# A change to a kernel

A Trainium2 kernel in Tile. Each change is traced through the code before it is run; then its result is given, and at the end why.

## The inputs

From the reference program:

~~~python
D_MODEL = 1024
BATCH = 1
SEQ = 1024
DEPTH = 1
GRID_W = 64
CTX_LEN = 256
HEAD_DIM = 64
N_Q_HEADS = 8
N_KV_HEADS = 2
GROUP = N_Q_HEADS // N_KV_HEADS
WINDOW = 128
BLOCK = 128
ROPE_THETA = 10000.0
N_FOURIER_GROUPS = 4
FOURIER_GROUP_CH = 128
FOURIER_W = N_FOURIER_GROUPS * FOURIER_GROUP_CH
Q_W = N_Q_HEADS * HEAD_DIM
KV_W = N_KV_HEADS * HEAD_DIM
IN_W = Q_W + 2 * KV_W + FOURIER_W + 2 * D_MODEL
D_FF = 2816
CONV_WIDTH = 3
EPS = 1e-6
NEG = -1e30
kernel_name = "hybrid_swa_fnet_convffn_dit_block"
_drawn_inputs = setup_inputs
def setup_inputs(seed: int = 0) -> dict:
    key = jax.random.key(seed)
    ks = jax.random.split(key, 19)
    f32 = jnp.float32
    D = D_MODEL
    def nrm(k, shape, s):
        return jax.random.normal(k, shape, f32) * s
    return {
        'x': nrm(ks[0], (BATCH, SEQ, D), 1.0),
        'c': nrm(ks[1], (BATCH, D), 1.0),
        'ctx': nrm(ks[2], (BATCH, CTX_LEN, D), 1.0),
        'c_ctx': nrm(ks[3], (D,), 1.0),
        'w_mod': nrm(ks[4], (DEPTH, D, 6 * D), 0.5 * D ** -0.5),
        'b_mod': nrm(ks[5], (DEPTH, 6 * D), 0.01),
        'g_pre1': 1.0 + nrm(ks[6], (DEPTH, D), 0.05),
        'g_post1': 1.0 + nrm(ks[7], (DEPTH, D), 0.05),
        'g_pre2': 1.0 + nrm(ks[8], (DEPTH, D), 0.05),
        'g_post2': 1.0 + nrm(ks[9], (DEPTH, D), 0.05),
        'w_in': nrm(ks[10], (DEPTH, D, IN_W), D ** -0.5),
        'sink': nrm(ks[11], (DEPTH, N_Q_HEADS), 0.5),
        'w_pa': nrm(ks[12], (DEPTH, Q_W, D), Q_W ** -0.5),
        'w_pf': nrm(ks[13], (DEPTH, FOURIER_W, D), FOURIER_W ** -0.5),
        'w_out': nrm(ks[14], (DEPTH, D, D), D ** -0.5),
        'w_up': nrm(ks[15], (DEPTH, D, 2 * D_FF), D ** -0.5),
        'conv_w': nrm(ks[16], (DEPTH, CONV_WIDTH, D_FF), CONV_WIDTH ** -0.5),
        'conv_b': nrm(ks[17], (DEPTH, D_FF), 0.01),
        'w_down': nrm(ks[18], (DEPTH, D_FF, D), D_FF ** -0.5),
    }
def setup_inputs(seed=0):
    import zlib
    import numpy as np
    out = dict(_drawn_inputs(seed))
    spreads = {}
    factors = {'b_mod': 3.678,
     'g_pre1': 3.364,
     'g_post1': 3.702,
     'g_pre2': 2.998,
     'g_post2': 3.798,
     'sink': 64.0,
     'conv_b': 28.297}
    for name, (base, spread) in spreads.items():
        noise = np.random.default_rng([zlib.crc32(name.encode()), seed]).standard_normal(out[name].shape)
        drawn = base * np.exp(spread * noise) if base else spread * noise
        out[name] = __import__('jax').numpy.asarray(drawn.astype(out[name].dtype))
    for name, factor in factors.items():
        out[name] = (out[name] * factor).astype(out[name].dtype)
    return out
~~~

## The kernel

This version passes the check below. Parts that the changes do not touch are left out, as marked.

~~~python
import math
from contextlib import ExitStack
import numpy as np
import concourse.bass as bass
import concourse.tile as tile
from concourse import mybir
from concourse._compat import with_exitstack
F = mybir.dt.float32
R = mybir.dt.float32r
AF = mybir.ActivationFunctionType
ALU = mybir.AluOpType
AX = mybir.AxisListType
P = 128
D = 1024
S = 1024
L = 256
NT = S // P
KT = D // P
NH, NKV, HD, GRP = 8, 2, 64, 4
FF = 2816
NF = FF // P
EPS = 1e-6
SCALE = HD ** -0.5
Q0, K0, V0, F0, GA0, GF0 = 0, 512, 640, 768, 1280, 2304
NEG = -1e30
VC, VCC, VG1, VG2, VSH1, VSC1, VSH2, VSC2, VCB, VCW = 0, 8, 16, 24, 32, 40, 48, 56, 64, 86
VROWS = VCW + 3 * NF
def fbits(ap):
    return ap.bitcast(F)
@with_exitstack
def block_kernel(ctx: ExitStack, tc: tile.TileContext, t: dict, out: bass.AP, dbg: dict):
    nc = tc.nc
    PSUM = bass.MemoryType.PSUM
    def pool(name, bufs=1, side=None, space=None):
        kw = {}
        if side:
            kw["side"] = side
        if space:
            kw["space"] = space
        return tc.alloc_tile_pool(name=name, bufs=bufs, reuse_waits="tile", **kw) if space != bass.MemoryType.DRAM else tc.alloc_tile_pool(name=name, bufs=bufs, space=space)
# ... lines 41 to 43 left out
    def dscr(name, shape, dtype=F):
        return dram.tile(shape, dtype, tag=name, name=name)
    def s(name, dtype=F):
        return spool.tile([P, 512], dtype, tag="s", name=name, bufs=40)
    load = nc.sync.dma_start
    store = nc.sync.dma_start
    copy = nc.scalar.copy
    def tt(out, a, b, op, eng=None):
        return (eng or nc.vector).tensor_tensor(out=out, in0=a, in1=b, op=op)
    def add(out, a, b, eng=None):
        return tt(out, a, b, ALU.add, eng)
    def sub(out, a, b, eng=None):
        return tt(out, a, b, ALU.subtract, eng)
    def mul(out, a, b, eng=None):
        return tt(out, a, b, ALU.mult, eng)
    def split(hi, lo, src, hi_eng="act"):
        if hi_eng == "act":
            copy(hi, src)
        else:
            nc.vector.tensor_copy(hi, src)
        sub(lo, src, fbits(hi))
    def mm3(ps, a, b, start, stop):
        (ah, al), (bh, bl) = a, b
        nc.tensor.matmul(ps, ah, bh, start=start, stop=False, skip_group_check=True)
        nc.tensor.matmul(ps, ah, bl, start=False, stop=False, skip_group_check=True)
        nc.tensor.matmul(ps, al, bh, start=False, stop=stop, skip_group_check=True)
    ident = const.tile([P, P], F, name="ident")
    load(out=ident, in_=t["ident"])
    ones = const.tile([P, P], F, name="ones")
    nc.vector.memset(ones, 1.0)
    vec = const.tile([P, VROWS], F, name="vec")
    sv = const.tile([P, 16], F, name="sv")
    ax = const.tile([P, 2, KT], F, name="ax")
    sx = const.tile([P, 2, KT], F, name="sx")
    a2 = const.tile([P, KT], F, name="a2")
    s2 = const.tile([P, KT], F, name="s2")
# ... lines 80 to 87 left out
    def tiny(name, n, bufs=4, dtype=F):
        return small.tile([P, n], dtype, tag=f"ty{n}", name=name, bufs=bufs)
# ... lines 90 to 103 left out
    def transpose8(xn, psf, name):
        res = []
        for kh in range(2):
            pt = psf(f"pt{name}{kh}")
            for k in range(4):
                nc.tensor.transpose(pt[:, k * P:(k + 1) * P], xn[kh][:, k * P:(k + 1) * P], ident)
            res.append(pt)
        return res
    MOV = {"P1": "B11", "P2": "B21", "P3": "B22", "P4": "T4n", "P5": "T1", "P6": "T2", "P7": "T3"}
    OPS = ("B11", "B21", "T2", "T1", "T3", "T4n", "B22")
    def hb_tiles(hp, ops, n, ta="ha", tb="hb"):
        res = {}
        for o in ops:
            a = [hp.tile([P, 3, 512], R, tag=ta, name=f"{o}a{i}", bufs=n) for i in range(2)]
            b = [hp.tile([P, 1, 512], R, tag=tb, name=f"{o}b{i}", bufs=n) for i in range(2)]
            res[o] = list(zip(a, b))
        return res
    def hb_put(hb, o, c, src):
        src = src.rearrange("p (k n) -> p k n", k=4)
        for i, ks in ((0, slice(0, 3)), (1, slice(3, 4))):
            split(*(x[i][:, :, c * P:(c + 1) * P] for x in hb[o]), src[:, ks, :])
    def moving(hb):
        return {o: [[a[:, 0, :], a[:, 1, :], a[:, 2, :], b[:, 0, :]] for a, b in hb[o]] for o in hb}
    def hb_tees(h, c, name):
        sub(h[c, 0], h[c + 4, 0], h[c, 0])
        t2 = s(f"t2{name}{c}")
        sub(t2, h[c + 4, 1], h[c, 0])
        sub(h[c + 4, 0], h[c + 4, 1], h[c + 4, 0], nc.gpsimd)
        return t2
    STA = {"P1": "A11", "P2": "A12", "P3": "S4", "P4": "A22", "P5": "S1", "P6": "S2", "P7": "S3"}
    BANK = {"P1": "X", "P6": "X", "P7": "X", "P4": "X", "P5": "Y", "P3": "Y", "P2": "Z"}
    FIRST = {"P1", "P5", "P2"}
    def wino_items(n, start=()):
        items = list(start)
        for i in range(n + 1):
            for p in ("P1", "P2", "P4", "P3", "P6", "P5", "P7"):
                j = i - 1 if p in ("P4", "P3") else i
                if 0 <= j < n and (j, p) not in items:
                    items.append((j, p))
        return items
    def wino(pairs, items, psf, hooks):
        st = [dict() for _ in pairs]
        def do_load(j):
            ld, _, nm, _, nk = pairs[j]
            q = {k: s(f"{k}_{nm}") for k in ("A11", "A12", "A21", "A22")}
            ld(q)
            st[j].update({k: v[:, :nk * P] for k, v in q.items()})
        def do_add(j):
            d, nm, w = st[j], pairs[j][2], pairs[j][4] * P
            for o in ("S1", "S2", "S3", "S4"):
                d[o] = s(f"{o}_{nm}")[:, :w]
            add(d["S1"], d["A21"], d["A22"], nc.gpsimd)
            sub(d["S2"], d["S1"], d["A11"], nc.gpsimd)
            sub(d["S3"], d["A11"], d["A21"], nc.gpsimd)
            sub(d["S4"], d["A12"], d["S2"], nc.gpsimd)
        def do_conv(j, p):
            nm, w = pairs[j][2], pairs[j][4] * P
            st[j][p] = (s(f"h{p}_{nm}", R)[:, :w], s(f"l{p}_{nm}", R)[:, :w])
            split(*st[j][p], st[j][STA[p]])
        def do_mm(j, p):
            d, (_, _, nm, hb, nk) = st[j], pairs[j]
            b = BANK[p]
            if p in FIRST:
                d[b] = psf(f"{b}_{nm}")
            hi, lo = d[p]
            bh, bl = hb[MOV[p]]
            for k in range(nk):
                mm3(d[b], (hi[:, k * P:(k + 1) * P], lo[:, k * P:(k + 1) * P]), (bh[k], bl[k]),
                    p in FIRST and k == 0, k == nk - 1)
        def do_evac(j, p):
            d, ev, nm = st[j], pairs[j][1], pairs[j][2]
            if p in ("P1", "P6", "P7"):
                d["s" + p] = s(f"sn{p}_{nm}")
                copy(d["s" + p], d["X"])
            q = {"P2": (11, "Z", "sP1"), "P3": (12, "Y", "sP6"), "P4": (21, "X", None), "P7": (22, "Y", "sP7")}.get(p)
            return ev(q[0], d[q[1]], d.get(q[2])) if q else None
        seen = {"l": set(), "a": set()}
        post = {}
        m = len(items)
        def run(k0=-12, k1=m):
            for k in range(k0, k1):
                for h in hooks.get(k, ()):
                    h()
                for ahead, what in ((11, "l"), (5, "a"), (3, "c")):
                    if 0 <= k + ahead < m:
                        j, p = items[k + ahead]
                        if what == "c":
                            do_conv(j, p)
                        elif j not in seen[what]:
                            seen[what].add(j)
                            (do_load if what == "l" else do_add)(j)
                if k >= 0:
                    do_mm(*items[k])
                    with tc.high_priority(offset=300):
                        post[k + 1] = do_evac(*items[k])
                    if post.get(k):
                        post[k]()
            if k1 == m and post.get(m):
                post[m]()
        return run
    psA = pool("psA", 1, space=PSUM)
    def ps(name):
        return psA.tile([P, 512], F, tag="ps", name=name, bufs=8)
    for r0 in range(0, VROWS, P):
        nr = min(P, VROWS - r0)
        vt = s(f"vt{r0}")
        load(out=vt[:nr, :P], in_=t["vecs"][r0:r0 + nr, :])
        pv = ps(f"pv{r0}")
        nc.tensor.transpose(pv[:, :nr], vt[:nr, :P], ident[:nr, :nr])
        copy(vec[:, r0:r0 + nr], pv[:, :nr])
    nc.scalar.activation(out=sv, in_=vec[:, VC:VC + 16], func=AF.Sigmoid)
    mul(sv, sv, vec[:, VC:VC + 16])
    hbp = pool("hb1", 1, side="right")
    hb = hb_tiles(hbp, ("B11", "T1"), 4, "ga", "gb")
    misc = pool("miscW", 1, side="left")
    x_in = t["x"]
    w_mod = t["w_mod"]
    hraw = {}
    def wm_load(k, c0):
        wm = misc.tile([P, 512], F, tag="wm", name=f"wm{c0}_{k}", bufs=6)
        load(out=wm, in_=w_mod[k * P:(k + 1) * P, c0:c0 + 512])
        return wm
    xs, wms = {}, {}
    def x_load(tk):
        xs[tk] = [s(f"x{tk}{i}") for i in range(2)]
        for i in range(2):
            load(out=xs[tk][i], in_=x_in[tk * P:(tk + 1) * P, i * 512:(i + 1) * 512])
    def wm_stage(kh):
        for w in range(2):
            for k in range(KT):
                i = (w * KT + k) % 16
                if i == 15:
                    wms[kh, w, k] = wm_load(k, w * D + kh * 512)
                    continue
                if i % 3 == 0:
                    st_ = hbp.tile([P, 3, 512], F, tag="ha", name=f"ws{kh}{i}", bufs=10)
                wms[kh, w, k] = st_[:, i % 3, :]
                load(out=wms[kh, w, k], in_=w_mod[k * P:(k + 1) * P, w * D + kh * 512:w * D + kh * 512 + 512])
    def x_stage(tk):
        xt = xs[tk]
        ss = tiny(f"ss{tk}", 2, 8)
        for i in range(2):
            nc.scalar.activation(out=ps(f"jx{tk}{i}"), in_=xt[i], func=AF.Square, accum_out=ss[:, i:i + 1])
        r = rstd_of(ss, f"x{tk}")
        nc.vector.tensor_scalar_mul(xt[0], xt[0], r)
        nc.gpsimd.tensor_scalar(out=xt[1], in0=xt[1], scalar1=r, scalar2=1.0, op0=ALU.mult, op1=ALU.mult)
    def affine(out, src, kh, act):
        for k in range(4):
            a, b = ax[:, 0, kh * 4 + k:kh * 4 + k + 1], sx[:, 0, kh * 4 + k:kh * 4 + k + 1]
            o, i = out[:, k * P:(k + 1) * P], src[:, k * P:(k + 1) * P]
            if act:
                nc.scalar.activation(out=o, in_=i, func=AF.Identity, scale=a, bias=b)
            else:
                nc.vector.tensor_scalar(out=o, in0=i, scalar1=a, scalar2=b, op0=ALU.mult, op1=ALU.add)
    def x_turn(tk):
        pt = transpose8(xs[tk], ps, f"x{tk}")
        for i in range(2):
            hraw[tk, i] = s(f"hr{tk}{i}")
        affine(hraw[tk, 0], pt[0], 0, tk % 2 == 0)
        if tk % 2 == 0:
            nc.vector.tensor_copy(hraw[tk, 1], pt[1])
        else:
            copy(hraw[tk, 1], pt[1])
    row = small.tile([2, 2, 512], F, tag="row", name="row", bufs=1)
    mods = {}
    def mod_acc(kh, w):
        acc = ps(f"ad{kh}{w}")
        for k in range(KT):
            nc.tensor.matmul(acc[:2, :], sv[:, k:16:8], wms[kh, w, k], start=k == 0, stop=k == KT - 1)
        mods[kh, w] = acc
    def mod_end(kh):
        for w in range(2):
            nc.vector.tensor_copy(row[:, w, :], mods[kh, w][:2, :])
        pm = ps(f"pm{kh}")
        for w in range(2):
            for k in range(4):
                o = (w * 4 + k) * 2
                nc.tensor.transpose(pm[:, o:o + 2], row[:, w, k * P:(k + 1) * P], ident[:2, :2])
        pmv = pm[:, :16].rearrange("p (w k c) -> p w c k", w=2, k=4)
        ks = slice(kh * 4, kh * 4 + 4)
        for c in range(2):
            add(sx[:, c, ks], pmv[:, 0, c, :], vec[:, VSH1 + kh * 4:VSH1 + kh * 4 + 4])
            add(ax[:, c, ks], pmv[:, 1, c, :], vec[:, VSC1 + kh * 4:VSC1 + kh * 4 + 4])
            nc.vector.scalar_tensor_tensor(out=ax[:, c, ks], in0=ax[:, c, ks], scalar=1.0, in1=vec[:, VG1 + kh * 4:VG1 + kh * 4 + 4],
                                           op0=ALU.add, op1=ALU.mult)
    t2s = {}
    def hb_half0(c):
        sub(hraw[c, 0], hraw[c + 4, 0], hraw[c, 0], nc.gpsimd)
        hb_put(hb, "T1", c, hraw[c, 0])
    def hb_half1():
        def mod(tk):
            affine(hraw[tk, 1], hraw[tk, 1], 1, tk % 4 == 0)
        for c in range(4):
            mod(c)
            hb_put(hb, "B21", c, hraw[c, 1])
        for c in range(4):
            mod(c + 4)
            t2s[c] = s(f"t2a{c}")
            sub(t2s[c], hraw[c + 4, 1], hraw[c, 0])
            hb_put(hb, "T2", c, t2s[c])
        for c in range(4):
            sub(hraw[c + 4, 0], hraw[c + 4, 1], hraw[c + 4, 0], nc.gpsimd)
            hb_put(hb, "T3", c, hraw[c + 4, 0])
        for c in range(4):
            sub(t2s[c], hraw[c, 1], t2s[c], nc.gpsimd)
            hb_put(hb, "T4n", c, t2s[c])
        for c in range(4):
            hb_put(hb, "B22", c, hraw[c + 4, 1])
    w_in = t["w_in"]
    ropet = [[misc.tile([P, 512], F, tag=f"rope{i}{h}", name=f"rope{i}{h}") for h in range(2)] for i in range(2)]
    def rope_load():
        for i in range(2):
            for h in range(2):
                load(out=ropet[i][h], in_=t["rope"][i, :, h * 512:(h + 1) * 512])
    SWAP = [(i + 16) % 32 for i in range(32)]
    def w_quads(w, c1, c2):
        def ld(q):
            for kh in range(2):
                for m, c in ((1, c1), (2, c2)):
                    load(out=q[f"A{m}{kh + 1}"].rearrange("p (k c) -> p k c", k=4),
                         in_=w[kh * 512:(kh + 1) * 512, c:c + P].rearrange("(k p) c -> p k c", p=P))
        return ld
    def raw_evac(post, name):
        def ev(q, pst, sn):
            d = s(f"c{q}_{name}")
            if sn is None:
                copy(d, pst)
            else:
                add(d, pst, sn)
            return lambda: post(q // 10 - 1, q % 10 - 1, d)
        return ev
    def rope_split(src, h, name):
        sh = s(f"sh{name}")
        nc.vector.stream_shuffle(sh, src, SWAP)
        mul(sh, sh, ropet[1][h], nc.gpsimd)
        mul(src, src, ropet[0][h])
        add(src, src, sh, nc.gpsimd)
        hi, lo = s(f"rh{name}", R), s(f"rl{name}", R)
        split(hi, lo, src)
        return hi, lo
    def post_kv(m, h, d):
        if m == 0:
            hi, lo = rope_split(d, h, f"k{h}")
            store(out=kh_d[:, h * 512:(h + 1) * 512], in_=fbits(hi))
            store(out=kl_d[:, h * 512:(h + 1) * 512], in_=fbits(lo))
        else:
            store(out=v_d[:, h * 512:(h + 1) * 512], in_=d)
    def post_q(j):
        def post(m, h, d):
            r = (j + m) * P
            hi, lo = rope_split(d, h, f"q{j + m}{h}")
            store(out=qh_d[r:r + P, h * 512:(h + 1) * 512], in_=fbits(hi))
            store(out=ql_d[r:r + P, h * 512:(h + 1) * 512], in_=fbits(lo))
        return post
    def post_g(j):
        def post(m, h, d):
            nc.scalar.activation(out=d, in_=d, func=AF.Sigmoid)
            store(out=(sga_d, sgf_d)[m][j * P:(j + 1) * P, h * 512:(h + 1) * 512], in_=d)
        return post
    ft = {}
    def post_f(j):
        def post(m, h, d):
            ft[j + m, h] = d
        return post
    mov = moving(hb)
    def w_in_pair(c1, c2, post, nm):
        return (w_quads(w_in, c1, c2), raw_evac(post, nm), nm, mov, 4)
    def g_pair(j):
        return w_in_pair(GA0 + j * P, GF0 + j * P, post_g(j), f"g{j}")
    pairs = [w_in_pair(K0, V0, post_kv, "kv")]
    for j in range(6):
        pairs.append(g_pair(j))
        if j in (1, 3):
            pairs.append(w_in_pair(Q0 + (j - 1) * P, Q0 + j * P, post_q(j - 1), f"q{j - 1}"))
    pairs += [w_in_pair(F0 + j * P, F0 + (j + 1) * P, post_f(j), f"f{j}") for j in (0, 2)]
    pairs += [g_pair(j) for j in (6, 7)]
    items = wino_items(len(pairs), [(0, "P1"), (1, "P1"), (0, "P5"), (1, "P5")])
    hooks = {}
    def at(k, *fns):
        hooks.setdefault(k, []).extend(fns)
    def gate_rows(i, h):
        def done(acc):
            pg = ps(f"pg{i}{h}")
            nc.tensor.matmul(pg, ones, acc, start=True, stop=True)
            bt, gp = s(f"bt{i}{h}"), s(f"gp{i}{h}")
            load(out=bt, in_=t["rows"][2 * i:2 * i + 1, h * 512:(h + 1) * 512].to_broadcast([P, 512]))
            load(out=gp, in_=t["rows"][2 * i + 1:2 * i + 2, h * 512:(h + 1) * 512].to_broadcast([P, 512]))
            add(bt, pg, bt)
            mul(bt, bt, gp, nc.gpsimd)
            store(out=gt_d[i, :, h * 512:(h + 1) * 512], in_=bt)
        return done
    def col_vec(w, h):
        def done(acc):
            pc = ps(f"pc{w}{h}")
            for k in range(4):
                nc.tensor.matmul(pc[:, k:k + 1], acc[:, k * P:(k + 1) * P], ones[:, 0:1], start=True, stop=True)
            ks = slice(h * 4, h * 4 + 4)
            if w == 0:
                add(s2[:, ks], pc[:, :4], vec[:, VSH2 + h * 4:VSH2 + h * 4 + 4])
            else:
                add(a2[:, ks], pc[:, :4], vec[:, VSC2 + h * 4:VSC2 + h * 4 + 4])
                nc.vector.scalar_tensor_tensor(out=a2[:, ks], in0=a2[:, ks], scalar=1.0, in1=vec[:, VG2 + h * 4:VG2 + h * 4 + 4],
                                               op0=ALU.add, op1=ALU.mult)
# ... lines 407 to 412 left out
    def adaln_load(i):
        wmt[i] = wm_load(i % KT, groups[i // KT][0])
    def adaln_step(i):
        g, k = divmod(i, KT)
        if k == 0:
            accs[g] = s(f"acc{g}")
            nc.vector.tensor_scalar_mul(accs[g], wmt[i], sv[:, 0:1])
        else:
            nc.vector.scalar_tensor_tensor(out=accs[g], in0=wmt[i], scalar=sv[:, k:k + 1], in1=accs[g], op0=ALU.mult, op1=ALU.add)
# ... lines 422 to 428 left out
    def ctx_norm(i):
        xt = [s(f"cx{i}{h}") for h in range(2)]
        ss = tiny(f"css{i}", 2, 8)
        for h in range(2):
            load(out=xt[h], in_=t["ctx"][i * P:(i + 1) * P, h * 512:(h + 1) * 512])
            junk = s(f"jc{i}{h}")
            nc.scalar.activation(out=junk, in_=xt[h], func=AF.Square, accum_out=ss[:, h:h + 1])
        r = rstd_of(ss, f"c{i}")
        for h in range(2):
            nc.vector.tensor_scalar_mul(xt[h], xt[h], r)
        cxt[i] = xt
    def ctx_turn(i):
        for kh, pt in enumerate(transpose8(cxt[i], ps, f"c{i}")):
            for k in range(4):
                kk = kh * 4 + k
                if i == 0 and k % 2 == 0:
                    hcr[kk // 2] = s(f"hcr{kk // 2}")
                o = (kk % 2) * L + i * P
                nc.vector.tensor_scalar(out=hcr[kk // 2][:, o:o + P], in0=pt[:, k * P:(k + 1) * P], scalar1=ax[:, 1, kk:kk + 1],
                                        scalar2=sx[:, 1, kk:kk + 1], op0=ALU.mult, op1=ALU.add)
    def ctx_split():
        for j in range(4):
            hc[j] = (s(f"hch{j}", R), s(f"hcl{j}", R))
            split(*hc[j], hcr[j])
    fold = {}
    tu = small.tile([P, 8], F, tag="tu", name="tu")
    tu2 = small.tile([P, 8], F, tag="tu2", name="tu2")
    pt_ = small.tile([P, 16], F, tag="pt_", name="pt_")
    def fold_group(g):
# ... lines 458 to 462 left out
        o = g * 4
        sub(tu[:, g:g + 1], pt_[:, o:o + 1], pt_[:, o + 1:o + 2])
        sub(tu2[:, g:g + 1], pt_[:, o + 2:o + 3], pt_[:, o + 3:o + 4])
        add(tu[:, g:g + 1], tu[:, g:g + 1], tu2[:, g:g + 1])
        nc.vector.tensor_copy(tu[:, 4 + g:5 + g], f1[:, 0:1])
        fe, fo = s(f"fe{g}"), s(f"fo{g}")
        add(fe[:, 1:], f0[:, 1:], f1[:, :0:-1])
        nc.vector.tensor_copy(fe[:, 0:1], f0[:, 0:1])
        sub(fo[:, 1:], f0[:, 1:], f1[:, :0:-1])
        nc.vector.memset(fo[:, 0:1], 0.0)
        fold[g] = (fe, fo)
    NI = len(items)
    at(NI - 13, lambda: ctx_norm(0), lambda: ctx_norm(1))
    for g in range(4):
        at(NI - 10 + 2 * g, lambda g=g: fold_group(g))
    at(NI - 8, lambda: ctx_turn(0))
    at(NI - 6, lambda: ctx_turn(1))
    at(NI - 4, ctx_split)
    run = wino(pairs, items, ps, hooks)
    wm_stage(0)
    for tk in range(4):
        x_load(tk)
    run(-12, -8)
    for tk in range(4, NT):
        x_load(tk)
    wm_stage(1)
    hb.update(hb_tiles(hbp, [o for o in OPS if o not in hb], 10))
    mov.update(moving(hb))
    mod_acc(0, 0)
    mod_acc(0, 1)
    x_stage(0)
    x_stage(1)
    mod_end(0)
    for tk in range(4):
        x_turn(tk)
        hb_put(hb, "B11", tk, hraw[tk, 0])
        x_stage(tk + 2)
        if tk == 1:
            run(-8, -3)
    run(-3, 1)
    for tk in range(4, NT):
        if tk + 2 < NT:
            x_stage(tk + 2)
        x_turn(tk)
        hb_half0(tk - 4)
        if tk == 5:
            run(1, 2)
    mod_acc(1, 0)
    mod_acc(1, 1)
    run(2, 3)
    mod_end(1)
    run(3, 4)
    hb_half1()
    rope_load()
    run(4, len(items))
    misc.release()
    hbp.release()
    mid = pool("mid", 1, side="right")
    def m2(name, dtype=F):
        return mid.tile([P, 512], dtype, tag="m", name=name, bufs=28)
    def mp(name, w, dtype=F):
        return mid.tile([P, 640], dtype, tag="p", name=name, bufs=12)[:, :w]
    def m4(name, dtype=F):
        return mid.tile([P, 1024], dtype, tag="l", name=name, bufs=6)
# ... lines 527 to 538 left out
    load(out=c128[:, :2 * P], in_=t["dftc"])
    alt = s("alt")
    load(out=alt, in_=t["alt"].to_broadcast([P, 512]))
# ... lines 542 to 544 left out
        load(out=wr.rearrange("p (k c) -> p k c", k=2), in_=w_in[j * 256:(j + 1) * 256, K0:K0 + 256].rearrange("(k p) c -> p k c", p=P))
# ... lines 546 to 556 left out
        load(out=fbits(kc[0:64, kv * L:(kv + 1) * L]), in_=fbits(kcs[kv * 64:(kv + 1) * 64, :L]))
        load(out=fbits(kc[64:128, kv * L:(kv + 1) * L]), in_=fbits(kcs[kv * 64:(kv + 1) * 64, L:]))
# ... lines 559 to 561 left out
    def v_stack(i, src):
        pv = ps(f"pvs{i}")
        for k in range(2):
            nc.tensor.transpose(pv[:, k * P:(k + 1) * P], src[:, k * P:(k + 1) * P], ident)
        vt = m2(f"vst{i}", R)
        hi = vt.rearrange("p (b x d) -> p b x d", b=4, x=2)
        pvv = pv[:, :256].rearrange("p (b d) -> p b d", b=4)
        copy(hi[:, :, 0, :], pvv)
        sub(hi[:, :, 1, :], pvv, fbits(hi[:, :, 0, :]))
        vst[2 * i] = (vt, 0)
        vst[2 * i + 1] = (vt, 2 * P)
    vT = [s(f"vT{h}") for h in range(2)]
    for h in range(2):
        load(out=vT[h], in_=v_d[:, h * 512:(h + 1) * 512])
# ... lines 576 to 581 left out
        load(out=fbits(kt_[0:64, :]), in_=kh_d[kv * 64:(kv + 1) * 64, :])
        load(out=fbits(kt_[64:128, :]), in_=kl_d[kv * 64:(kv + 1) * 64, :])
# ... lines 584 to 586 left out
    tuo = small.tile([P, 8], F, tag="tuo", name="tuo")
# ... lines 588 to 591 left out
    def ps1(name, tag="ps", bufs=2):
        return psB.tile([P, 512], F, tag=tag, name=name, bufs=bufs)
    four, chan = {}, {}
    def dft_chan(g):
        chan[g] = []
        for w in range(2):
            pa_ = ps1(f"pab{g}{w}", "pt")
            for j in range(4):
                nc.tensor.matmul(pa_[:, j * P:(j + 1) * P], fold[g][w][:, j * P:(j + 1) * P], c128[:, w * P:(w + 1) * P], start=True, stop=True)
            hi, lo = s(f"abh{g}{w}", R), s(f"abl{g}{w}", R)
            split(hi, lo, pa_)
            chan[g].append((hi, lo))
# ... lines 604 to 617 left out
    mask = miscA.tile([P, 1152], F, tag="mask", name="mask")
    load(out=mask, in_=t["mask"])
    snk = miscA.tile([P, NH], F, tag="snk", name="snk")
    load(out=snk, in_=t["sink"].to_broadcast([P, NH]))
    nsnk = miscA.tile([P, NH], F, tag="nsnk", name="nsnk")
    nc.vector.tensor_scalar_mul(nsnk, snk, -1.0)
    aT = {(kv, h): m4(f"aT{kv}{h}") for kv in range(NKV) for h in range(2)}
    def att_load(b, kv):
        nm = f"{b}{kv}"
        qs = []
        for i, src in enumerate((qh_d, ql_d)):
            q_ = miscA.tile([P, 512], R, tag="q", name=f"qs{nm}{i}", bufs=6)
            for half in range(2):
                load(out=fbits(q_[half * 64:half * 64 + 64, :]).rearrange("p (g q) -> p g q", g=GRP),
                     in_=src[kv * 256:(kv + 1) * 256, b * P:(b + 1) * P].rearrange("(g d) q -> d g q", d=HD))
            qs.append(q_)
        return qs
    class Unit:
        def __init__(self, b, kv):
            self.b, self.kv, self.nm = b, kv, f"{b}{kv}"
            self.k0, self.k1 = max(0, b - 1), min(NT, b + 2)
            self.nl = (self.k1 - self.k0) * P
            self.w = self.nl + L
            mo = P if b == 0 else 0
            self.mk = mask[:, 640:640 + self.w] if b == NT - 1 else mask[:, mo:mo + self.w]
            self.tiles = list(range(self.k0, self.k1)) + [8, 9]
            self.qs = att_load(b, kv)
            self.pt, self.parts = [], {}
        def score(self, g):
# ... lines 647 to 649 left out
            ssc = psB.tile([P, 1024], F, tag="ss", name=f"ss{self.nm}{g}", bufs=2)
# ... lines 651 to 658 left out
        def guard(self):
            hs = slice(self.kv * GRP, self.kv * GRP + GRP)
            self.m = tiny(f"nm{self.nm}", 4, 16)
            nc.vector.scalar_tensor_tensor(out=self.m, in0=self.mx, scalar=-SCALE, in1=nsnk[:, hs], op0=ALU.mult, op1=ALU.min)
            self.es, self.sm = tiny(f"es{self.nm}", 4, 16), tiny(f"sm{self.nm}", 4, 16)
            add(self.es, snk[:, hs], self.m)
            nc.scalar.activation(out=self.es, in_=self.es, func=AF.Exp)
        def exp(self, g):
            nc.scalar.activation(out=self.pt[g], in_=self.pt[g], func=AF.Exp, scale=SCALE, bias=self.m[:, g:g + 1], accum_out=self.sm[:, g:g + 1])
        def norm(self):
            add(self.sm, self.sm, self.es)
            nc.vector.reciprocal(out=self.sm, in_=self.sm)
            for g in range(GRP):
                nc.gpsimd.tensor_scalar(out=self.pt[g], in0=self.pt[g], scalar1=self.sm[:, g:g + 1], scalar2=1.0, op0=ALU.mult, op1=ALU.mult)
        def turn(self, j):
            pp = ps1(f"pp{self.nm}{j}", "pt")
            for g in range(GRP):
                nc.tensor.transpose(pp[:, g * P:(g + 1) * P], self.pt[g][:, j * P:(j + 1) * P], ident)
            self.parts[j] = (m2(f"ph{self.nm}{j}", R), m2(f"pl{self.nm}{j}", R))
            split(*self.parts[j], pp)
        def prod(self, j):
            if j == 0:
                self.po = ps1(f"po{self.nm}")
            n = len(self.tiles)
            vt, off = vst[self.tiles[j]]
            v_ = vt[:, off + self.kv * P:off + (self.kv + 1) * P]
            for i in range(2):
                nc.tensor.matmul(self.po, v_, self.parts[j][i], start=j == 0 and i == 0, stop=j == n - 1 and i == 1, skip_group_check=True)
        def fold(self):
            tp = m2(f"tp{self.nm}")
            copy(tp[64:128, :], self.po[0:64, :])
            a4 = aT[self.kv, self.b // 4].rearrange("p (k n) -> p k n", k=2)
            c0 = (self.b % 4) * P
            for e in range(2):
                add(a4[e * 64:(e + 1) * 64, :, c0:c0 + P],
                    self.po[64:128, :].rearrange("p (k e n) -> p k e n", k=2, e=2)[:, :, e, :],
                    tp[64:128, :].rearrange("p (k e n) -> p k e n", k=2, e=2)[:, :, e, :])
    def merge_w(w, j, nm):
        raw = s(f"w{nm}{j}")
        load(out=raw.rearrange("p (k c) -> p k c", k=4), in_=w[:, j * P:(j + 1) * P].rearrange("(k p) c -> p k c", p=P))
        hi, lo = s(f"wh{nm}{j}", R), s(f"wl{nm}{j}", R)
        split(hi, lo, raw)
        return hi, lo
    pfw, pfs = {}, {}
    def pf_weights(j):
        if j < KT:
            pfw[j] = merge_w(t["w_pf"], j, "pf")
# ... lines 706 to 719 left out
    def att_split(h):
        for kv in range(NKV):
            for k in range(2):
                j = kv * 2 + k
                ah[j, h] = (s(f"ah{j}{h}", R), s(f"al{j}{h}", R))
                split(*ah[j, h], aT[kv, h][:, k * 512:(k + 1) * 512])
# ... lines 726 to 748 left out
    def pf_half(i):
        return lambda part: pf_tile(i // 2, i % 2, part)
    U = [(b, kv) for b in range(NT) for kv in range(NKV)]
    NU = len(U)
    def unit(i):
        if 0 <= i < NU and isinstance(U[i], tuple):
            U[i] = Unit(*U[i])
        return U[i] if 0 <= i < NU else None
# ... lines 757 to 777 left out
    def ps(name):
        return psC.tile([P, 512], F, tag="ps", name=name, bufs=8)
    hbl = pool("hbl", 1, side="left")
    miscO = pool("miscO", 1, side="left")
    G1 = [miscO.tile([P, 512], F, tag=f"G1{h}", name=f"G1{h}") for h in range(2)]
    for h in range(2):
        load(out=G1[h], in_=gt_d[0, :, h * 512:(h + 1) * 512])
    def so(name):
        return miscO.tile([P, 512], F, tag="so", name=name, bufs=9)
    ow = pool("ow", 1, side="right")
    def o2(name, tag, n):
        return ow.tile([P, 512], R, tag=tag, name=name, bufs=n)
    msp, wo, w0s = {}, {}, []
    def wo_load(k, h):
        raw = s(f"wor{k}{h}")
        load(out=raw, in_=t["w_out"][k * P:(k + 1) * P, h * 512:(h + 1) * 512])
        if h == 0:
            if k == 0:
                w0 = [hbl.tile([P, 3, 512], R, tag="ha", name=f"w0a{i}", bufs=4)[:, j, :] for i in range(4) for j in range(3)]
                w0s.extend(w0 + [hbl.tile([P, 1, 512], R, tag="hb", name=f"w0b{i}", bufs=4)[:, 0, :] for i in range(4)])
            wo[k, h] = (w0s[2 * k], w0s[2 * k + 1])
        else:
            wo[k, h] = (o2(f"woh{k}{h}", "w1", 16), o2(f"wol{k}{h}", "w1", 16))
        split(*wo[k, h], raw)
# ... lines 802 to 804 left out
        load(out=sg, in_=sga_d[j * P:(j + 1) * P, h * 512:(h + 1) * 512])
        load(out=mf, in_=mf_d[j * P:(j + 1) * P, h * 512:(h + 1) * 512])
# ... lines 807 to 819 left out
    h2, y0, zn, xr = {}, {}, {}, {}
    ssy = small.tile([P, NT, 2], F, tag="ssy", name="ssy")
    def y_mm(tk, h):
        y = ps(f"y{tk}{h}")
        ts_ = slice((tk % 4) * P, (tk % 4) * P + P)
        for k in range(KT):
            mm3(y, tuple(x[:, ts_] for x in msp[k, tk // 4]), wo[k, h], k == 0, k == KT - 1)
        if h == 1:
            xr[tk] = [so(f"xr{tk}{i}") for i in range(2)]
            for i in range(2):
                load(out=xr[tk][i], in_=x_in[tk * P:(tk + 1) * P, i * 512:(i + 1) * 512])
        nc.scalar.activation(out=so(f"jy{tk}{h}"), in_=y, func=AF.Square, accum_out=ssy[:, tk, h:h + 1])
        return y
    def y_post(tk, y1, last=False):
        xt = xr[tk]
        r = rstd_of(ssy[:, tk, :], f"y{tk}")
        ss2 = tiny(f"zs{tk}", 2, 8)
        zn[tk] = []
        for h, y in ((0, y0[tk]), (1, y1)):
            z = s(f"z{tk}{h}")
            nc.vector.scalar_tensor_tensor(out=z, in0=y, scalar=r, in1=G1[h], op0=ALU.mult, op1=ALU.mult)
            add(xt[h], xt[h], z, None if last else nc.gpsimd)
            store(out=x1_d[tk * P:(tk + 1) * P, h * 512:(h + 1) * 512], in_=xt[h])
            nc.scalar.activation(out=z, in_=xt[h], func=AF.Square, accum_out=ss2[:, h:h + 1])
            zn[tk].append(z)
        r = rstd_of(ss2, f"z{tk}")
        for h in range(2):
            (nc.vector if last else nc.gpsimd).tensor_scalar(out=zn[tk][h], in0=xt[h], scalar1=r, scalar2=1.0, op0=ALU.mult, op1=ALU.mult)
    def y_turn(tk):
        for kh, pt in enumerate(transpose8(zn[tk], ps, f"z{tk}")):
            h2[tk, kh] = s(f"h2{tk}{kh}")
            for k in range(4):
                kk = kh * 4 + k
                if kh == 0:
                    nc.scalar.activation(out=h2[tk, kh][:, k * P:(k + 1) * P], in_=pt[:, k * P:(k + 1) * P], func=AF.Identity,
                                         scale=a2[:, kk:kk + 1], bias=s2[:, kk:kk + 1])
                else:
                    nc.vector.tensor_scalar(out=h2[tk, kh][:, k * P:(k + 1) * P], in0=pt[:, k * P:(k + 1) * P], scalar1=a2[:, kk:kk + 1],
                                            scalar2=s2[:, kk:kk + 1], op0=ALU.mult, op1=ALU.add)
    for tk in range(NT):
# ... lines 860 to 863 left out
    for tk in range(NT):
# ... lines 865 to 879 left out
    HF = NF // 2
    CH = [(c, min(3, HF - c)) for c in range(0, HF, 3)]
    g_d = {(c, kh): dscr(f"g_d{c}{kh}", [nk * P, S]) for c, (_, nk) in enumerate(CH) for kh in range(2)}
    def up_pair(f):
        gt = {}
        def finish():
            u = ubuf[f % 2]
            cw = [vec[:, VCW + w * NF + f:VCW + w * NF + f + 1] for w in range(3)]
            tb = miscF[0].tile([P, S], F, tag="tb", name=f"tb{f}", bufs=2)
            nc.scalar.activation(out=tb, in_=u[:, 1:1025], func=AF.Identity, scale=cw[1], bias=vec[:, VCB + f:VCB + f + 1])
            nc.vector.scalar_tensor_tensor(out=tb, in0=u[:, 0:1024], scalar=cw[0], in1=tb, op0=ALU.mult, op1=ALU.add)
            nc.vector.scalar_tensor_tensor(out=tb, in0=u[:, 2:1026], scalar=cw[2], in1=tb, op0=ALU.mult, op1=ALU.add)
            nc.scalar.activation(out=tb, in_=tb, func=AF.Silu)
            kh, r = divmod(f, HF)
            c = r // 3
            for h in range(2):
                mul(gt[h], gt[h], tb[:, h * 512:(h + 1) * 512])
                store(out=g_d[c, kh][(r % 3) * P:(r % 3 + 1) * P, h * 512:(h + 1) * 512], in_=gt[h])
        def ev(q, pst, sn):
            u = ubuf[f % 2]
            if q == 11:
                add(u[:, 1:513], pst, sn)
            elif q == 22:
                gt[1] = s(f"gg{f}")
                add(gt[1], pst, sn)
            elif q == 21:
                gt[0] = s(f"gf{f}")
                copy(gt[0], pst)
            else:
                add(u[:, 513:1025], pst, sn)
                return finish
# ... lines 911 to 914 left out
    def d_load(c, kh, n):
        k0, nk = CH[c]
        res = []
        for k in range(nk):
            raw = s(f"wd{c}{kh}{n}{k}")
            r = (kh * HF + k0 + k) * P
            load(out=raw, in_=w_down[r:r + P, n * 512:(n + 1) * 512])
            res.append(raw)
        return res
    def d_put(c, o, src):
        slot = (c * 7 + OPS.index(o)) % 9
        parts = []
        for i in range(2):
            if slot < 7:
                hp, n = (hbl, 4) if slot < 2 else (hbp, 10)
                a = hp.tile([P, 3, 512], R, tag="ha", name=f"d{o}{c}{i}", bufs=n)
                parts.append([a[:, k, :] for k in range(3)])
            else:
                hp, n = (hbl, 4) if slot == 7 and i == 0 else (hbp, 10)
                parts.append([hp.tile([P, 1, 512], R, tag="hb", name=f"d{o}{c}{i}{k}", bufs=n)[:, 0, :] for k in range(3)])
# ... lines 935 to 937 left out
    def d_prep(c):
        R_ = {}
        nk = CH[c][1]
        def b11():
            R_[11] = d_load(c, 0, 0)
            d_put(c, "B11", R_[11])
        def b21():
            d_put(c, "B21", d_load(c, 1, 0))
        def tees():
            R_[12] = d_load(c, 0, 1)
            R_[22] = d_load(c, 1, 1)
            for k in range(nk):
                sub(R_[11][k], R_[12][k], R_[11][k], nc.gpsimd)
            R_["T2"] = [s(f"dT2{c}{k}") for k in range(nk)]
            for k in range(nk):
                sub(R_["T2"][k], R_[22][k], R_[11][k])
            for k in range(nk):
                sub(R_[12][k], R_[22][k], R_[12][k], nc.gpsimd)
        def t4():
            r = d_load(c, 1, 0)
            for k in range(nk):
                sub(R_["T2"][k], r[k], R_["T2"][k], nc.gpsimd)
        return [b11, b21, tees, lambda: d_put(c, "T2", R_["T2"]), lambda: d_put(c, "T1", R_[11]), lambda: d_put(c, "T3", R_[12]),
                lambda: (t4(), d_put(c, "T4n", R_["T2"])), lambda: d_put(c, "B22", R_[22])]
    miscD, yd = [], {}
    G2 = []
    ssd = small.tile([P, NT, 2], F, tag="ssd", name="ssd")
    x1t = {}
    def y_tile(i, n):
        if (i * 2 + n) < 5:
            return s(f"yd{i}{n}")
        return miscD[0].tile([P, 512], F, tag="yd", name=f"yd{i}{n}", bufs=11)
    def down_pair(c, m):
        k0, nk = CH[c]
        last = c == len(CH) - 1
        def ld(q):
            for kh in range(2):
                for i in range(2):
                    load(out=q[f"A{i + 1}{kh + 1}"][:, :nk * P].rearrange("p (k c) -> p k c", k=nk),
                         in_=g_d[c, kh][:, (2 * m + i) * P:(2 * m + i + 1) * P].rearrange("(k p) c -> p k c", p=P))
        def finish(i, n):
            y = yd[i, n]
            nc.scalar.activation(out=s(f"jd{i}{n}"), in_=y, func=AF.Square, accum_out=ssd[:, i, n:n + 1])
            if (i, 1 - n) not in x1t:
                for h in range(2):
                    x1t[i, h] = s(f"xf{i}{h}")
                    load(out=x1t[i, h], in_=x1_d[i * P:(i + 1) * P, h * 512:(h + 1) * 512])
                return
            r = rstd_of(ssd[:, i, :], f"d{i}")
            for h in range(2):
                y = yd[i, h]
                nc.vector.scalar_tensor_tensor(out=y, in0=y, scalar=r, in1=G2[h], op0=ALU.mult, op1=ALU.mult)
                add(y, y, x1t[i, h])
                store(out=out[i * P:(i + 1) * P, h * 512:(h + 1) * 512], in_=y)
        def ev(q, pst, sn):
            i, n = 2 * m + q // 10 - 1, q % 10 - 1
            if c == 0:
                yd[i, n] = y_tile(i, n)
                if sn is None:
                    copy(yd[i, n], pst)
                else:
                    add(yd[i, n], pst, sn)
                return None
            y = yd[i, n]
            if sn is None:
                add(y, y, pst)
                return (lambda: finish(i, n)) if last else None
            add(sn, sn, pst)
            def post():
                add(y, y, sn, None if last and m == NT // 2 - 1 else nc.gpsimd)
                if last:
                    finish(i, n)
            return post
        return ev, ld
    pairs = [(w_quads(t["w_up"], f * P, FF + f * P), up_pair(f), f"u{f}", moving(hb), 4) for f in range(NF)]
    for c in range(len(CH)):
        for m in range(NT // 2):
            ev, ld = down_pair(c, m)
            pairs.append((ld, ev, f"d{c}{m}", dmov[c], CH[c][1]))
    items = wino_items(len(pairs), [(0, "P1"), (0, "P2"), (1, "P1"), (1, "P2"), (0, "P6"), (1, "P6"), (0, "P5"), (1, "P5"), (0, "P7"), (1, "P7"),
                                    (0, "P4"), (0, "P3")])
    pos = {it: k for k, it in enumerate(items)}
    hooks = {}
    for c in range(len(CH)):
        jl = NF + 4 * c - 1
        f = d_prep(c)
        if c == 0:
            when = ("P1", "P2", "P2", "P6", "P5", "P7", "P4", "P3")
            when = [pos[jl, p] + 1 for p in when]
        else:
            when = [pos[jl - 1, "P6"], pos[jl - 1, "P7"], pos[jl - 1, "P7"]] + [pos[jl, p] + 1 for p in ("P1", "P2", "P6", "P5", "P7")]
        for k, fn in zip(when, f):
            at(k, fn)
    def swap_misc():
        miscF[0].release()
        miscD.append(pool("miscD", 1, side="left"))
    def load_g2():
        for h in range(2):
            G2.append(s(f"G2{h}"))
            load(out=G2[h], in_=gt_d[1, :, h * 512:(h + 1) * 512])
    at(pos[NF - 1, "P3"] + 2, swap_misc)
    at(pos[NF + 12, "P1"], load_g2)
    run = wino(pairs, items, ps, hooks)
    run(-12, -6)
    y_post(NT - 2, y1[NT - 2])
    y_turn(NT - 3)
    for c in range(4):
        hb_put(hb, "B21", c, h2[c, 1])
    run(-6, 0)
    y_post(NT - 1, y1[NT - 1], last=True)
    miscO.release()
    miscF.append(pool("miscF", 1, side="left"))
    for i in range(2):
        u = miscF[0].tile([P, S + 2], F, tag=f"u{i}", name=f"u{i}")
        nc.vector.memset(u[:, 0:1], 0.0)
        nc.vector.memset(u[:, S + 1:S + 2], 0.0)
        ubuf.append(u)
    run(0, 1)
    y_turn(NT - 2)
    run(1, 3)
    t2 = {}
    for c in range(3):
        t2[c] = hb_tees(h2, c, "f")
        hb_put(hb, "T2", c, t2[c])
    y_turn(NT - 1)
    t2[3] = hb_tees(h2, 3, "f")
    hb_put(hb, "T2", 3, t2[3])
    for c in range(4):
        hb_put(hb, "T1", c, h2[c, 0])
    run(3, 4)
    for c in range(4):
        hb_put(hb, "T3", c, h2[c + 4, 0])
    for c in range(4):
        sub(t2[c], h2[c, 1], t2[c], nc.gpsimd)
        hb_put(hb, "T4n", c, t2[c])
    for c in range(4):
        hb_put(hb, "B22", c, h2[c + 4, 1])
    run(4, len(items))
    miscD[0].release()
    hbl.release()
    hbp.release()
    psC.release()
    small.release()
# ... lines 1081 to 1132 left out
def kernel(**inputs):
    import concourse.bacc as _bacc
    from concourse.bass_utils import run_bass_kernel_spmd as _run
    a = _arrays({k: np.asarray(v) for k, v in inputs.items()})
    nc = _bacc.Bacc("TRN2", target_bir_lowering=False, num_devices=1, dynamic_dma_scratch_size=2048)
    t = {k: nc.dram_tensor(f"in_{k}", v.shape, mybir.dt.from_np(v.dtype), kind="ExternalInput").ap() for k, v in a.items()}
    o = nc.dram_tensor("out_0", (S, D), F, kind="ExternalOutput").ap()
    with tile.TileContext(nc) as tc:
        block_kernel(tc, t, o, {})
    r = _run(nc, [{f"in_{k}": v for k, v in a.items()}], core_ids=[0])
    return r.results[0]["out_0"].reshape(1, S, D)
~~~

## The check

Each version is built for the chip and then run in the instruction-level simulator with its race detector on. The run must end, and the outputs must be finite and agree with the reference within bounds. A version can fail by a data race, a semaphore race, a deadlock, NaN or inf, wrong values, a read of memory that it has not written, or a refusal by the build. The simulator fills memory that was never written with NaN and refuses most reads of bytes that still belong to an earlier tile. Tile gives a tile its slot at its first write; tiles of one tag take their slots in the order in which the code first writes them, while other ready work may be reordered; a deadlock over slots is found when the kernel is built. The race detector takes semaphore waits and drains, with what follows from them, as order. Queue order serves between TensorE's matmuls and transposes, except in the row-tile case below; on another engine it does not order a compute instruction's write after an earlier compute instruction's read, whatever the distance. It also counts as data races, when nothing orders them, two engines on one PSUM bank and 32-partition quadrant, reads included; two matmuls from different row tiles of one tiling mode into one bank and quadrant; and two Pool instructions in which different Q7 cores both read or both write the same 16 partitions, the cores being counted from each operand's start partition. A wait on an engine's compute instruction covers its earlier compute instructions. Most reads of SBUF or PSUM bytes last written under another tensor's name are refused, padding included.

## Change 1, to the kernel above

~~~diff
--- before.py
+++ after.py
@@ -124,12 +124,22 @@
             split(*(x[i][:, :, c * P:(c + 1) * P] for x in hb[o]), src[:, ks, :])
     def moving(hb):
         return {o: [[a[:, 0, :], a[:, 1, :], a[:, 2, :], b[:, 0, :]] for a, b in hb[o]] for o in hb}
-    def hb_tees(h, c, name):
+    def hb_tees(hb, h, c, name):
         sub(h[c, 0], h[c + 4, 0], h[c, 0])
         t2 = s(f"t2{name}{c}")
         sub(t2, h[c + 4, 1], h[c, 0])
         sub(h[c + 4, 0], h[c + 4, 1], h[c + 4, 0], nc.gpsimd)
+        hb_put(hb, "T2", c, t2)
         return t2
+    def hb_rest(hb, h, t2):
+        for c in range(4):
+            hb_put(hb, "T3", c, h[c + 4, 0])
+        for c in range(4):
+            sub(t2[c], h[c, 1], t2[c], nc.gpsimd)
+            hb_put(hb, "T4n", c, t2[c])
+        for c in range(4):
+            hb_put(hb, "B22", c, h[c + 4, 1])
+    START = [(0, "P1"), (1, "P1"), (0, "P2"), (1, "P2"), (0, "P6"), (1, "P6"), (0, "P5"), (1, "P5"), (0, "P7"), (1, "P7"), (0, "P4"), (0, "P3")]
     STA = {"P1": "A11", "P2": "A12", "P3": "S4", "P4": "A22", "P5": "S1", "P6": "S2", "P7": "S3"}
     BANK = {"P1": "X", "P6": "X", "P7": "X", "P4": "X", "P5": "Y", "P3": "Y", "P2": "Z"}
     FIRST = {"P1", "P5", "P2"}
@@ -143,11 +153,12 @@
         return items
     def wino(pairs, items, psf, hooks):
         st = [dict() for _ in pairs]
-        def do_load(j):
+        def do_load(j, keys=("A11", "A21", "A12", "A22")):
             ld, _, nm, _, nk = pairs[j]
-            q = {k: s(f"{k}_{nm}") for k in ("A11", "A12", "A21", "A22")}
-            ld(q)
-            st[j].update({k: v[:, :nk * P] for k, v in q.items()})
+            for k in keys:
+                if k not in st[j]:
+                    st[j][k] = s(f"{k}_{nm}")[:, :nk * P]
+                    ld(k, st[j][k])
         def do_add(j):
             d, nm, w = st[j], pairs[j][2], pairs[j][4] * P
             for o in ("S1", "S2", "S3", "S4"):
@@ -200,7 +211,7 @@
                         post[k]()
             if k1 == m and post.get(m):
                 post[m]()
-        return run
+        return run, do_load
     psA = pool("psA", 1, space=PSUM)
     def ps(name):
         return psA.tile([P, 512], F, tag="ps", name=name, bufs=8)
@@ -261,9 +272,9 @@
             hraw[tk, i] = s(f"hr{tk}{i}")
         affine(hraw[tk, 0], pt[0], 0, tk % 2 == 0)
         if tk % 2 == 0:
-            nc.vector.tensor_copy(hraw[tk, 1], pt[1])
+            (affine(hraw[tk, 1], pt[1], 1, False) if tk >= 4 else nc.vector.tensor_copy(hraw[tk, 1], pt[1]))
         else:
-            copy(hraw[tk, 1], pt[1])
+            (affine(hraw[tk, 1], pt[1], 1, True) if tk >= 4 else copy(hraw[tk, 1], pt[1]))
     row = small.tile([2, 2, 512], F, tag="row", name="row", bufs=1)
     mods = {}
     def mod_acc(kh, w):
@@ -286,29 +297,6 @@
             add(ax[:, c, ks], pmv[:, 1, c, :], vec[:, VSC1 + kh * 4:VSC1 + kh * 4 + 4])
             nc.vector.scalar_tensor_tensor(out=ax[:, c, ks], in0=ax[:, c, ks], scalar=1.0, in1=vec[:, VG1 + kh * 4:VG1 + kh * 4 + 4],
                                            op0=ALU.add, op1=ALU.mult)
-    t2s = {}
-    def hb_half0(c):
-        sub(hraw[c, 0], hraw[c + 4, 0], hraw[c, 0], nc.gpsimd)
-        hb_put(hb, "T1", c, hraw[c, 0])
-    def hb_half1():
-        def mod(tk):
-            affine(hraw[tk, 1], hraw[tk, 1], 1, tk % 4 == 0)
-        for c in range(4):
-            mod(c)
-            hb_put(hb, "B21", c, hraw[c, 1])
-        for c in range(4):
-            mod(c + 4)
-            t2s[c] = s(f"t2a{c}")
-            sub(t2s[c], hraw[c + 4, 1], hraw[c, 0])
-            hb_put(hb, "T2", c, t2s[c])
-        for c in range(4):
-            sub(hraw[c + 4, 0], hraw[c + 4, 1], hraw[c + 4, 0], nc.gpsimd)
-            hb_put(hb, "T3", c, hraw[c + 4, 0])
-        for c in range(4):
-            sub(t2s[c], hraw[c, 1], t2s[c], nc.gpsimd)
-            hb_put(hb, "T4n", c, t2s[c])
-        for c in range(4):
-            hb_put(hb, "B22", c, hraw[c + 4, 1])
     w_in = t["w_in"]
     ropet = [[misc.tile([P, 512], F, tag=f"rope{i}{h}", name=f"rope{i}{h}") for h in range(2)] for i in range(2)]
     def rope_load():
@@ -317,11 +305,10 @@
                 load(out=ropet[i][h], in_=t["rope"][i, :, h * 512:(h + 1) * 512])
     SWAP = [(i + 16) % 32 for i in range(32)]
     def w_quads(w, c1, c2):
-        def ld(q):
-            for kh in range(2):
-                for m, c in ((1, c1), (2, c2)):
-                    load(out=q[f"A{m}{kh + 1}"].rearrange("p (k c) -> p k c", k=4),
-                         in_=w[kh * 512:(kh + 1) * 512, c:c + P].rearrange("(k p) c -> p k c", p=P))
+        def ld(key, q):
+            c, kh = (c1, c2)[int(key[1]) - 1], int(key[2]) - 1
+            load(out=q.rearrange("p (k c) -> p k c", k=4),
+                 in_=w[kh * 512:(kh + 1) * 512, c:c + P].rearrange("(k p) c -> p k c", p=P))
         return ld
     def raw_evac(post, name):
         def ev(q, pst, sn):
@@ -377,7 +364,7 @@
             pairs.append(w_in_pair(Q0 + (j - 1) * P, Q0 + j * P, post_q(j - 1), f"q{j - 1}"))
     pairs += [w_in_pair(F0 + j * P, F0 + (j + 1) * P, post_f(j), f"f{j}") for j in (0, 2)]
     pairs += [g_pair(j) for j in (6, 7)]
-    items = wino_items(len(pairs), [(0, "P1"), (1, "P1"), (0, "P5"), (1, "P5")])
+    items = wino_items(len(pairs), START)
     hooks = {}
     def at(k, *fns):
         hooks.setdefault(k, []).extend(fns)
@@ -478,14 +465,18 @@
     at(NI - 8, lambda: ctx_turn(0))
     at(NI - 6, lambda: ctx_turn(1))
     at(NI - 4, ctx_split)
-    run = wino(pairs, items, ps, hooks)
+    run, pre = wino(pairs, items, ps, hooks)
     wm_stage(0)
     for tk in range(4):
         x_load(tk)
-    run(-12, -8)
+    for j in range(2):
+        pre(j, ("A11",))
+    wm_stage(1)
     for tk in range(4, NT):
         x_load(tk)
-    wm_stage(1)
+    for j in range(2):
+        pre(j)
+    rope_load()
     hb.update(hb_tiles(hbp, [o for o in OPS if o not in hb], 10))
     mov.update(moving(hb))
     mod_acc(0, 0)
@@ -494,26 +485,37 @@
     x_stage(1)
     mod_end(0)
     for tk in range(4):
+        if tk < 2:
+            x_stage(tk + 2)
         x_turn(tk)
         hb_put(hb, "B11", tk, hraw[tk, 0])
-        x_stage(tk + 2)
-        if tk == 1:
-            run(-8, -3)
-    run(-3, 1)
-    for tk in range(4, NT):
-        if tk + 2 < NT:
-            x_stage(tk + 2)
-        x_turn(tk)
-        hb_half0(tk - 4)
-        if tk == 5:
-            run(1, 2)
+    run(-12, 0)
     mod_acc(1, 0)
+    run(0, 1)
     mod_acc(1, 1)
+    run(1, 2)
+    x_stage(4)
+    x_stage(5)
+    mod_end(1)
+    for c in range(4):
+        affine(hraw[c, 1], hraw[c, 1], 1, c == 0)
+        hb_put(hb, "B21", c, hraw[c, 1])
+    x_stage(6)
+    x_turn(4)
+    x_stage(7)
+    x_turn(5)
     run(2, 3)
-    mod_end(1)
+    t2s = {}
+    for c in range(2):
+        t2s[c] = hb_tees(hb, hraw, c, "a")
+    x_turn(6)
+    x_turn(7)
     run(3, 4)
-    hb_half1()
-    rope_load()
+    for c in range(2, 4):
+        t2s[c] = hb_tees(hb, hraw, c, "a")
+    for c in range(4):
+        hb_put(hb, "T1", c, hraw[c, 0])
+    hb_rest(hb, hraw, t2s)
     run(4, len(items))
     misc.release()
     hbp.release()
@@ -970,11 +972,10 @@
     def down_pair(c, m):
         k0, nk = CH[c]
         last = c == len(CH) - 1
-        def ld(q):
-            for kh in range(2):
-                for i in range(2):
-                    load(out=q[f"A{i + 1}{kh + 1}"][:, :nk * P].rearrange("p (k c) -> p k c", k=nk),
-                         in_=g_d[c, kh][:, (2 * m + i) * P:(2 * m + i + 1) * P].rearrange("(k p) c -> p k c", p=P))
+        def ld(key, q):
+            i, kh = int(key[1]) - 1, int(key[2]) - 1
+            load(out=q.rearrange("p (k c) -> p k c", k=nk),
+                 in_=g_d[c, kh][:, (2 * m + i) * P:(2 * m + i + 1) * P].rearrange("(k p) c -> p k c", p=P))
         def finish(i, n):
             y = yd[i, n]
             nc.scalar.activation(out=s(f"jd{i}{n}"), in_=y, func=AF.Square, accum_out=ssd[:, i, n:n + 1])
@@ -1014,8 +1015,7 @@
         for m in range(NT // 2):
             ev, ld = down_pair(c, m)
             pairs.append((ld, ev, f"d{c}{m}", dmov[c], CH[c][1]))
-    items = wino_items(len(pairs), [(0, "P1"), (0, "P2"), (1, "P1"), (1, "P2"), (0, "P6"), (1, "P6"), (0, "P5"), (1, "P5"), (0, "P7"), (1, "P7"),
-                                    (0, "P4"), (0, "P3")])
+    items = wino_items(len(pairs), START)
     pos = {it: k for k, it in enumerate(items)}
     hooks = {}
     for c in range(len(CH)):
@@ -1037,7 +1037,7 @@
             load(out=G2[h], in_=gt_d[1, :, h * 512:(h + 1) * 512])
     at(pos[NF - 1, "P3"] + 2, swap_misc)
     at(pos[NF + 12, "P1"], load_g2)
-    run = wino(pairs, items, ps, hooks)
+    run, pre = wino(pairs, items, ps, hooks)
     run(-12, -6)
     y_post(NT - 2, y1[NT - 2])
     y_turn(NT - 3)
@@ -1057,21 +1057,13 @@
     run(1, 3)
     t2 = {}
     for c in range(3):
-        t2[c] = hb_tees(h2, c, "f")
-        hb_put(hb, "T2", c, t2[c])
+        t2[c] = hb_tees(hb, h2, c, "f")
     y_turn(NT - 1)
-    t2[3] = hb_tees(h2, 3, "f")
-    hb_put(hb, "T2", 3, t2[3])
+    t2[3] = hb_tees(hb, h2, 3, "f")
     for c in range(4):
         hb_put(hb, "T1", c, h2[c, 0])
     run(3, 4)
-    for c in range(4):
-        hb_put(hb, "T3", c, h2[c + 4, 0])
-    for c in range(4):
-        sub(t2[c], h2[c, 1], t2[c], nc.gpsimd)
-        hb_put(hb, "T4n", c, t2[c])
-    for c in range(4):
-        hb_put(hb, "B22", c, h2[c + 4, 1])
+    hb_rest(hb, h2, t2)
     run(4, len(items))
     miscD[0].release()
     hbl.release()
~~~

### Trace

**Step 1. The hunks in diff order.**
- `hb_tees` gains `hb` and puts T2 itself. `hb_rest` (T3, T4n, B22) and `START` are new.
- `do_load` takes `keys`, and allocates one "s" tile and calls `ld(k, tile)` per key.
- `wino` returns `run, do_load`.
- `x_turn` applies `affine` straight from `pt[1]` when `tk >= 4`.
- `hb_half0` and `hb_half1` go.
- `w_quads` and `down_pair` get per-key `ld`.
- Both item lists use `START`.
- The first prologue is reordered: loads, `rope_load`, `x_stage`, `mod_acc`, `mod_end`, B21, tees and the `run` pieces.
- The second prologue calls the new helpers.

**Step 2. Do the per-key loads fetch the same bytes?** The old code filled `A{m}{kh+1}` from column block m and row half kh. The new line is `c, kh = (c1, c2)[int(key[1]) - 1], int(key[2]) - 1`. A12 therefore gives c1, kh=1, as before. A21 gives c2, kh=0, also as before. In `down_pair`, `i` comes from `key[1]` and kh from `key[2]`, matching `A{i+1}{kh+1}`. The tile passed is already cut to `:nk * P`, so `k=nk` divides it, and `w_quads` pairs have nk=4. When `run` reaches `do_load(0)` after `pre(0)`, `if k not in st[j]` skips every key. No load is doubled or lost.

**Step 3. Is the PSUM accumulation order still right under `START`?** Bank X takes P1, P6, P7, P4; Y takes P5, then P3; Z takes P2. `START` runs P1, P2, P6, P5, P7, P4, P3 for pair 0. `sP1` is copied before P2, `sP6` before P3, and quadrant 22 reads Y after P5 and before P3. X is opened only by P1 with `start`. Pair 1 gets P4 and P3 at i=2, after its P7. The sums hold. Each pair's X, Y and Z have a bank each, so one group's start does not clear another's bits; the Trainium skill's PSUM page confines that clear to the bank.

**Step 4. Are moving operands written before each product?** In the first wino, `run(0,1)` and `run(1,2)` are (0,P1) and (1,P1), needing B11, put for tk 0..3. `run(2,3)` is (0,P2), needing B21, put for c 0..3 just before. `run(3,4)` is (1,P2). Item 4 is (0,P6), needing T2; all four tees, T1 and `hb_rest` precede `run(4, ...)`. In the second wino, `run(1,3)` becomes (1,P1),(0,P2) and B21 was put before `run(-6,0)`. Every operand has its writer.

**Step 5. The modulation.** `affine(..., 1, ...)` reads `ax[:,0,4:8]`, written by `mod_end(1)`. `x_turn(4..7)` and the c<4 affines all follow `mod_end(1)`. ScalarE and VectorE may read PSUM, and the outputs lie in SBUF. The tees compute T1 = h[c+4,0]-h[c,0], T2 = h[c+4,1]-T1, T3 = h[c+4,1]-h[c+4,0] and T4n = h[c,1]-T2, as the removed code did. `x_stage(tk)` precedes `x_turn(tk)` for every tk: 2 and 3 in the loop, 4 and 5 before `mod_end(1)`, 6 before turn 4, 7 before turn 5.

**Step 6. Staging slots.** Tag "ha" has 10 slots. Each `wm_stage` writes 5 tiles (i=0,3,6,9,12), so both fill it exactly. The next "ha" first write is B21, after `mod_acc(1,0)` and `mod_acc(1,1)` read the last stage. B11 and T1 use "ga", which has 4. This closes.

**Step 7. Does tag "s" (40) overflow in the first prologue?** x gives 16 and the quads 8: 24. Each `x_turn` trades two for two.
- Adds for pairs 0 and 1: +8, and two A21 die: 30. Convs of (0,P1),(1,P1),(0,P2): each +2 with one source freed: 33.
- k=0: conv (1,P2) 35, then 34; `sP1` 35; the P1 split pair dies: 33.
- k=1: item 12 is (2,P1), four loads: 37; conv (0,P6) 39, then 38; `sP1` 39, then 37.
- k=2: conv (1,P6) 39, then 38; after P2 and its evacuation: 36.
- Two `t2`: 38.
- k=3: conv (0,P5): 40 while S1 is still live.

**Step 8. The 40 checked by listing.** hraw 16, t2 2, A22 2, S1/S3/S4 of two pairs 6, P2 split of pair 1 2, P6 splits 4, `sP1` 1, `c11_kv` 1, pair 2's quad 4: 38, plus 2. It fits with nothing spare. After it: 39, then 37 after (1,P2), `c11_g0` 38, then 37. The post of (0,P2) runs at k=3: `sh` 38, freed, then hi and lo 39, ending at 36. Two more `t2` make 38, then the T1 puts free four. This is where splitting the tees into two and two matters. The `adaln` hook positions are partly left out; an accumulator live by k=3 would make 41, which the printed lines do not show.

**Step 9. The same tag in the second prologue.** Swapping (1,P1) and (0,P2) keeps both `sP1` tiles for a while: at k=2, 37 plus 2 is 39. After it 35, since (0,P2) goes into `ubuf`. Four `t2` give 39, but T1 is put before `run(3,4)`, freeing four h2 tiles: 35, then 37 in the conv. It fits.

**Step 10. PSUM slots (8).** At the worst of the first prologue, X_kv, ad10, ad11 and X_g0 are open: 4, plus transient `jx` tiles. `mod_end(1)` frees two; each `x_turn` takes two briefly. No cycle forms.

**Step 11. Rope and ordering.** `rope_load` now precedes the first `rope_split`, which runs as the post at k=3; it used to follow the `run(3,4)` call, when no post was due. The `ropet` tiles are single-buffer and written once. The moved T1 subs go from Pool to VectorE with all SBUF operands at partition 0; Tile's semaphores order them.

**Step 12. Weighing.** No wrong operand, missing writer or bank clash was found. The riskiest new access is the P5 split at k=3, taking the 39th and 40th "s" slots; `bufs=40` closes it by the count of step 8. The residual danger is a slot deadlock from a left-out hook. The forecast is a pass.

Verdict before the run: it passes the check (chance of passing: 82 in 100).

### Result

The version passed the check.

## Why change 1 passed

A near version read memory that it had not written, or went out of bounds:

~~~text
RuntimeError: Attempt to read data for sbuf tensor rope00_116 (id: 25) accessed memory that's uninitialized
~~~

From that version to this one:

~~~diff
--- before.py
+++ after.py
@@ -477,4 +477,5 @@
     for j in range(2):
         pre(j)
+    rope_load()
     hb.update(hb_tiles(hbp, [o for o in OPS if o not in hb], 10))
     mov.update(moving(hb))
@@ -516,5 +517,4 @@
         hb_put(hb, "T1", c, hraw[c, 0])
     hb_rest(hb, hraw, t2s)
-    rope_load()
     run(4, len(items))
     misc.release()
~~~

`rope_split` reads `ropet[1][h]` and `ropet[0][h]`, whose sole writer is `rope_load()`. Tile derives dependencies from the order in which the code issues accesses, so the load must stand before the first read.

`START` moves that read. In the old list (0,"P2") was item 4, so its post ran at k=5, inside `run(4, len(items))`, after `rope_load()`. With `START` it is item 2: `post[3]` is stored at k=2, and `run(3, 4)` calls it through `if post.get(k): post[k]()`. That is `post_kv(0, 0, d)`, which calls `rope_split(d, 0, "k0")`. What keeps it right is `rope_load()` placed after the two `pre(j)` calls, ahead of every `run`.

The near version kept `rope_load()` after `hb_rest`, just before `run(4, len(items))`. Its reads at k=3 then preceded the load in code, so no wait on the load could be made for them. The message names `rope00`, which is `ropet[0][0]`; the reader is likely `mul(src, src, ropet[0][h])` in that first post, since no instruction is named. The rule comes from the code order and the message.

On a chip. No chip run of this version is shown, and a pass in the simulator leaves that open.

The trace in hindsight. The forecast was right. Step 11 decided it: `rope_load()` now precedes the first `rope_split`, and "when no post was due" is correct, since the old items 2 and 3 were P5, whose evacuation returns nothing.

The recount of steps 7 and 8 gives 38 tiles before the k=3 conv and 40 during it.

Step 12 named the P5 split at k=3 as riskiest, whereas the near version broke on the rope tiles. The doubt in step 8 about a left-out accumulator is settled for the build: no slot deadlock arose. Step 9 assumes that left-out lines hold no further "s" tiles there.

To carry over. When an item list is reordered, recompute the trip at which each deferred post first runs, and check that every constant table it reads is loaded earlier in the code than that trip.
